# A change to a kernel

A Trainium2 kernel in Tile for eight cores. Each change is traced through the code before it is run; then its result is given, and at the end why.

## The inputs

From the reference program:

~~~python
D_MODEL = 1024
BATCH = 1
SEQ = 512
DEPTH = 2
N_MIXERS = 2
EPS = 1e-6
LRU_WIDTH = 1280
LRU_BLOCKS = 10
LRU_BLOCK_W = LRU_WIDTH // LRU_BLOCKS
LRU_CONV = 4
LRU_C = 8.0
N_HEADS = 16
HEAD_DIM = 64
N_KV = 4
GROUP = N_HEADS // N_KV
N_BRANCH = 3
CMP_BLOCK = 32
CMP_STRIDE = 16
CMP_HIDDEN = 256
SEL_BLOCK = 64
N_SELECT = 8
WINDOW = 512
Q_BLOCK = 64
FORCED_BONUS = 1e4
NEG = -1e30
Q_COLS = N_HEADS * HEAD_DIM
KV_COLS = 2 * N_KV * HEAD_DIM
NSA_IN = Q_COLS + N_BRANCH * KV_COLS + N_BRANCH * N_HEADS
D_FF = 3072
FFN_CONV = 3
kernel_name = "hybrid_rglru_nsa_convffn"
~~~

The reference program's inputs, by name, type and shape, before any split over the cores:

~~~text
x: bfloat16 [1, 512, 1024]
lru_norm_g: bfloat16 [1, 1024]
lru_w_in: bfloat16 [1, 1024, 2560]
lru_conv_w: bfloat16 [1, 4, 1280]
lru_conv_b: bfloat16 [1, 1280]
lru_gate_w: bfloat16 [1, 2, 10, 128, 128]
lru_gate_b: bfloat16 [1, 2, 1280]
lru_a_param: bfloat16 [1, 1280]
lru_w_out: bfloat16 [1, 1280, 1024]
nsa_norm_g: bfloat16 [1, 1024]
nsa_w_in: bfloat16 [1, 1024, 2608]
nsa_cmp_pos: bfloat16 [1, 2, 32, 64]
nsa_cmp_w1: bfloat16 [1, 2, 2048, 256]
nsa_cmp_b1: bfloat16 [1, 2, 256]
nsa_cmp_w2: bfloat16 [1, 2, 256, 64]
nsa_w_out: bfloat16 [1, 1024, 1024]
ffn_norm_g: bfloat16 [2, 1024]
ffn_w_in: bfloat16 [2, 1024, 6144]
ffn_conv_w: bfloat16 [2, 3, 3072]
ffn_conv_b: bfloat16 [2, 3072]
ffn_w_out: bfloat16 [2, 3072, 1024]
final_norm_g: bfloat16 [1024]
~~~

## The kernel

This version passes the check below.

~~~python
from contextlib import ExitStack
import numpy as np
import ml_dtypes
import concourse.bass as bass
import concourse.tile as tile
from concourse import mybir
BF = mybir.dt.bfloat16
F32 = mybir.dt.float32
A = mybir.AluOpType
AF = mybir.ActivationFunctionType
X = mybir.AxisListType.X
GROUPS = [list(range(8))]
ALLC = ("core_a", "core_b", "hbm")
S = 512
N = 256
EPS = 1e-6
NEG = -1e30
bf16 = ml_dtypes.bfloat16
def input_shard_spec():
    return {
        "lru_w_out": (None, None, ALLC),
        "nsa_norm_g": (None, ALLC),
        "ffn_norm_g": (None, ALLC),
        "final_norm_g": (ALLC,),
        "nsa_w_out": (None, None, ALLC),
        "ffn_conv_w": (None, None, ALLC),
        "ffn_conv_b": (None, ALLC),
        "ffn_w_out": (None, None, ALLC),
    }
def _consts():
    ident = np.eye(128, dtype=np.float32)
    t = np.arange(128)
    tri = np.where(t[None, :] > t[:, None], NEG, 0.0)
    cm = np.zeros((128, 4, 32))
    for qt in range(4):
        tok = qt * 128 + t
        end = 16 * np.arange(32) + 31
        cm[:, qt, :] = np.where(end[None, :] <= tok[:, None], 0.0, NEG)
    cb = np.concatenate([tri, cm.reshape(128, 128)], axis=1).astype(bf16)
    pos = np.arange(S)
    hi, lo = 2 * (pos // 2), pos % 2
    one, zero = np.ones(S), np.zeros(S)
    kaug = np.concatenate([np.stack([one, zero, zero, hi, lo, hi, lo]),
                           np.stack([zero, one, zero, hi, lo, hi, lo])]).astype(bf16)
    b = np.arange(32)
    chi, clo, z32 = 16 * b, np.full(32, 15.5), np.zeros(32)
    caug = np.stack([z32, z32, z32 + 1, chi, clo, chi, clo]).astype(bf16)
    slopes = (2.0 ** (-8.0 * np.arange(1, 17) / 16)).astype(np.float32)
    shi = slopes.astype(bf16).astype(np.float32)
    slo = slopes - shi
    z = np.zeros(16)
    qa = np.stack([z, z, z, shi, shi, slo, slo], axis=1)
    qaug = np.repeat(qa[:, :, None], S, axis=2).astype(bf16)
    return ident.astype(bf16), cb, kaug, caug, np.ascontiguousarray(qaug.reshape(112, S))
def kernel(tc, ins, outs):
    E = mybir.EngineType
    with tc.manual_schedule(engines={E.PE, E.Activation, E.DVE, E.Pool, E.SP}):
        _body(tc, ins, outs)
def _body(tc, ins, outs):
    nc = tc.nc
    out = outs[0]
    pe, ve, sc, gp, sy = nc.tensor, nc.vector, nc.scalar, nc.gpsimd, nc.sync
    sc.preload_act_table_set("natural_log_exp_and_others")
    pidp = gp.partition_id()
    idn, cbn, kaugn, caugn, qaugn = _consts()
    id_d, cb_d = nc.inline_tensor(idn, name="idn"), nc.inline_tensor(cbn, name="cbn")
    ka_d, ca_d, qa_d = (nc.inline_tensor(kaugn, name="kan"), nc.inline_tensor(caugn, name="can"),
                        nc.inline_tensor(qaugn, name="qan"))
    es = ExitStack()
    W = es.enter_context(tc.sbuf_pool(name="W", bufs=1))
    R = es.enter_context(tc.sbuf_pool(name="R", bufs=1))
    wk = es.enter_context(tc.sbuf_pool(name="wk", bufs=2))
    ps = es.enter_context(tc.psum_pool(name="ps", bufs=1))
    def MM(shape=(128, N), dt=F32, tag="mm", name="mm"):
        return ps.tile(list(shape), dt, tag=tag, bufs=6 if tag == "mm" else 2, name=name)
    identt = W.tile([128, 128], BF, name="identt")
    cb = W.tile([128, 256], BF, name="cb")
    cf = W.tile([128, 257], F32, name="cf")
    ident = identt[:]
    tri, cmask = cb[:, 0:128], cb[:, 128:256].rearrange("p (q b) -> p q b", q=4)
    identf, onesf, valid = cf[:, 0:128], cf[:, 128:256], cf[:, 256:257]
    lwx = W.tile([128, 8, 256], BF, name="lwx")
    lwy = W.tile([128, 8, 256], BF, name="lwy")
    gw = W.tile([128, 2, 2, 128], BF, name="gw")
    lwo = W.tile([128, 10, 128], BF, name="lwo")
    fwi = [[W.tile([128, 8, 384], BF, name=f"fwi{h}") for h in range(2)], None]
    fwo = [W.tile([128, 8, 3, 128], BF, name="fwo"), None]
    wq = W.tile([128, 8, 128], BF, name="wq")
    wk12 = W.tile([128, 8, 2, 64], BF, name="wk12")
    wkv0 = W.tile([128, 8, 2, 64], BF, name="wkv0")
    wv12 = W.tile([128, 8, 134], BF, name="wv12")
    wg48 = W.tile([128, 8, 48], BF, name="wg48")
    nwo = W.tile([128, 8, 128], BF, name="nwo")
    w1 = [W.tile([128, 16, 256], BF, name=f"w1{kv}") for kv in range(2)]
    w2 = W.tile([128, 2, 2, 64], BF, name="w2")
    onesb = W.tile([128, 1], BF, name="onesb")
    mhalf = W.tile([128, 2], F32, name="mhalf")
    gcol = W.tile([128, 12], F32, name="gcol")
    fcw = W.tile([128, 2, 4, 3], BF, name="fcw")
    fcd = [W.tile([128, 3, 3, 128], BF, name=f"fcd{l}") for l in range(2)]
    fcwf = W.tile([128, 2, 4, 3], F32, name="fcwf")
    apad = W.tile([128, 3, 2 + S], BF, name="apad")
    ru = [[R.tile([128, 8, N], BF, name=f"ru{c}{b}") for b in range(2)] for c in range(2)]
    rh = [[R.tile([128, 8, N], BF, name=f"rh{s}{c}") for c in range(2)] for s in range(3)]
    rs = [[R.tile([128, 8, 2], F32, name=f"rs{s}{c}") for c in range(2)] for s in range(3)]
    rm = [[R.tile([128, 8, N], BF, name=f"rm{c}{i}") for i in range(3)] for c in range(2)]
    ro = [R.tile([128, 8, N], BF, name=f"ro{c}") for c in range(2)]
    x = ins["x"]
    L = es.enter_context(ExitStack())
    lp = L.enter_context(tc.sbuf_pool(name="lp", bufs=1))
    lx = lp
    xt = [lx.tile([128, 1024], BF, name=f"xt{t}") for t in range(4)]
    sy.dma_start(out=xt[0][:], in_=x[0, 0:128, :])
    sy.dma_start(out=identt[:], in_=id_d[:, :])
    sy.dma_start(out=xt[1][:], in_=x[0, 128:256, :])
    grow = lp.tile([12, 128], BF, name="grow")
    prow = lp.tile([8, 256], BF, name="prow")
    sy.dma_start(out=grow[0:8], in_=ins["lru_norm_g"][0].rearrange("(k c) -> k c", k=8))
    for t in (2, 3):
        sy.dma_start(out=xt[t][:], in_=x[0, t * 128:(t + 1) * 128, :])
    pid = sy.partition_id()
    b0 = (pid % 5) * 256
    lwi = ins["lru_w_in"]
    def load_lw(dst, off):
        for kk in range(2):
            sy.dma_start(out=dst[:, kk * 4:(kk + 1) * 4, :],
                         in_=lwi[0, kk * 512:(kk + 1) * 512, bass.ds(b0 + off, 256)].rearrange("(k p) c -> p k c", p=128))
    sy.dma_start(out=prow[4:5], in_=ins["lru_a_param"][0:1, bass.ds(b0, 256)])
    sy.dma_start(out=prow[0:4], in_=ins["lru_conv_w"][0, :, bass.ds(b0, 256)])
    sy.dma_start(out=prow[5:7], in_=ins["lru_gate_b"][0, :, bass.ds(b0, 256)])
    sy.dma_start(out=prow[7:8], in_=ins["lru_conv_b"][0:1, bass.ds(b0, 256)])
    load_lw(lwx, 1280)
    gp.dma_start(out=grow[8:10], in_=ins["ffn_norm_g"][:, :])
    gp.dma_start(out=grow[10:11], in_=ins["nsa_norm_g"][0:1])
    for g in range(2):
        sy.dma_start(out=gw[:, g], in_=ins["lru_gate_w"][0, g, bass.ds((pid % 5) * 2, 2)].rearrange("b c d -> c b d"))
    load_lw(lwy, 0)
    xo = lp.tile([128, 4, 128], BF, name="xo")
    sy.dma_start(out=xo[:], in_=x[0, :, bass.ds(pid * 128, 128)].rearrange("(t p) c -> p t c", p=128))
    sy.dma_start(out=lwo[:], in_=ins["lru_w_out"][0].rearrange("(b p) d -> p b d", p=128))
    def ffn_loads(l):
        res = []
        for kk in range(4):
            for h in range(2):
                dst = fwi[l][h][:, kk * 2:(kk + 1) * 2, :]
                res.append((dst, ins["ffn_w_in"][l, kk * 256:(kk + 1) * 256, bass.ds(pid * 384 + 3072 * h, 384)].rearrange(
                    "(k p) c -> p k c", p=128), dst[0:1, 0, 0:1]))
        for hh in range(4):
            dst = fwo[l][:, hh * 2:hh * 2 + 2]
            res.append((dst.rearrange("p r i d -> p r (i d)"),
                        ins["ffn_w_out"][l, hh * 768:(hh + 1) * 768].rearrange("(r p i) d -> p r (i d)", p=128, i=3),
                        dst[0:1, 0, 0, 0:1]))
        return res
    for dst, src, _ in ffn_loads(0):
        sy.dma_start(out=dst, in_=src)
    for l in range(2):
        sy.dma_start(out=fcw[:, l, 0:3, :], in_=ins["ffn_conv_w"][l].rearrange("k (p i) -> p k i", i=3))
        sy.dma_start(out=fcw[:, l, 3, :], in_=ins["ffn_conv_b"][l].rearrange("(p i) -> p i", i=3))
    sy.dma_start(out=cb[:], in_=cb_d[:, :])
    nwr = ins["nsa_w_in"][0].rearrange("(k p) c -> p k c", p=128)
    g64 = (pid // 2) * 64
    pend = []
    def later(dst, src, mark):
        pend.append((dst, src, mark))
    def load(n=1):
        for _ in range(n):
            if pend:
                dst, src, mark = pend.pop(0)
                gp.memset(mark, 0.0)
                sy.dma_start(out=dst, in_=src)
    for kk in range(2):
        later(wq[:, 4 * kk:4 * kk + 4], nwr[:, 4 * kk:4 * kk + 4, bass.ds(pid * 128, 128)], wq[0:1, 4 * kk, 0:1])
    later(wg48[:], nwr[:, :, 2560:2608], wg48[0:1, 0, 0:1])
    for br in (1, 2, 0):
        for kv in range(2):
            off = 1024 + 512 * br + 256 * kv
            dst = wkv0[:, :, kv, :] if br == 0 else (wk12[:, :, br - 1, :] if kv == 0 else
                                                    wv12[:, :, (br - 1) * 64:br * 64])
            later(dst, nwr[:, :, bass.ds(g64 + off, 64)], dst[0:1, 0, 0:1])
    for kv in range(2):
        later(w2[:, kv], ins["nsa_cmp_w2"][0, kv].rearrange("(t p) d -> p t d", p=128), w2[0:1, kv, 0, 0:1])
        for j in range(2):
            for ih in range(2):
                dst = w1[kv][64 * j:64 * j + 64, 8 * ih:8 * ih + 8]
                later(dst, ins["nsa_cmp_w1"][0, kv, 1024 * j + 512 * ih:1024 * j + 512 * ih + 512].rearrange(
                    "(i d) h -> d i h", d=64), dst[0:1, 0, 0:1])
    for r in range(2):
        dst = nwo[:, 4 * r:4 * r + 4]
        later(dst, ins["nsa_w_out"][0, 512 * r:512 * r + 512].rearrange("(k p) d -> p k d", p=128), dst[0:1, 0, 0:1])
    for _ in range(3):
        dst, src, _m = pend.pop(0)
        sy.dma_start(out=dst, in_=src)
    shared = [t[:] for s in ru for t in s] + [t[:] for s in rh for t in s] + [t[:] for s in rs for t in s] + \
             [t[:] for s in rm for t in s] + [t[:] for t in ro]
    state = {"i": 0}
    def ag(dst, src, pat="R p f -> S p R f"):
        cc = state["cc"]
        sem = cc.sems[state["i"]]
        state["i"] += 1
        inc = cc.remote_dma_broadcast_einops(dst, src, remote_sem=sem, repeat=pat)
        cc.wait_inc(sem, inc, acquire=[dst])
    warm = lp.tile([128, 512], BF, name="warm", tag="th")
    ve.memset(warm[:], 0.0)
    pw = MM([128, 512], name="pw")
    for _ in range(6):
        pe.matmul(pw[:], warm[:, 0:128], warm[:], start=True, stop=True)
    ve.memset(onesf, 1.0)
    ve.memset(valid, 1.0)
    ve.memset(valid[0:31], 0.0)
    ve.memset(mhalf[:], -0.5)
    ve.memset(onesb[:], 1.0 / 1024)
    xpad = lp.tile([128, 2, 3 + S], BF, name="xpad")
    ve.memset(xpad[:, :, 0:3], 0.0)
    ve.memset(apad[:, :, 0:2], 0.0)
    hs = lp.tile([128, 2, S], F32, name="hs")
    us = [W.tile([128, 2, N], BF, name=f"us{c}") for c in range(2)]
    xT = [lx.tile([128, 8, N], BF, name=f"xT{c}") for c in range(2)]
    gbh = lp.tile([128, 2, 2], F32, name="gbh")
    pcol = lp.tile([128, 2, 8], F32, name="pcol")
    sp = lp.tile([128, 2, 3], F32, name="sp")
    cdiag = lp.tile([128, 2, 4, 128], BF, name="cdiag")
    def gain_cols():
        pg = MM([128, 12], BF, tag="aux", name="pg")
        pe.transpose(pg[:, 0:8], grow[0:8, :], ident[0:8, 0:8])
        ve.tensor_copy(gcol[:, 0:8], pg[:, 0:8])
    def gain_cols2():
        pg = MM([128, 12], BF, tag="aux", name="pg")
        pe.transpose(pg[:, 0:11], grow[0:11, :], ident[0:11, 0:11])
        ve.tensor_copy(gcol[:, 8:11], pg[:, 8:11])
    def lru_cols():
        pp = MM([128, 2, 8], BF, tag="aux", name="pp")
        for b in range(2):
            pe.transpose(pp[:, b, :], prow[:, b * 128:(b + 1) * 128], ident[0:8, 0:8])
        ve.tensor_copy(pcol[:], pp[:])
        ap_ = pcol[:, :, 4]
        ve.scalar_tensor_tensor(sp[:, :, 0], ap_, -1.0, ap_, A.mult, A.max)
    def lru_cols2():
        ap_ = pcol[:, :, 4]
        sc.activation(sp[:, :, 1], sp[:, :, 0], AF.Exp, scale=-1.0)
        sc.activation(sp[:, :, 1], sp[:, :, 1], AF.Ln, bias=1.0)
        for k in range(4):
            gp.tensor_scalar(cdiag[:, 1, k, :], ident, pcol[:, 1, k:k + 1], None, A.mult)
        for k in range(4):
            ve.tensor_scalar(cdiag[:, 0, k, :], ident, pcol[:, 0, k:k + 1], None, A.mult)
    def lru_cols3():
        gp.tensor_scalar(gbh[:], pcol[:, :, 5:7], 0.5, None, A.mult)
        ap_ = pcol[:, :, 4]
        gp.tensor_scalar(sp[:, :, 2], ap_, -1.0, 0.0, A.mult, A.max)
        gp.tensor_tensor(sp[:, :, 2], sp[:, :, 2], sp[:, :, 1], A.add)
        gp.tensor_scalar(sp[:, :, 2], sp[:, :, 2], -4.0, None, A.mult)
    ssx = [lp.tile([128, 2], F32, name=f"ssx{c}") for c in range(2)]
    rcx = [lp.tile([128, 2], F32, name=f"rcx{c}") for c in range(2)]
    def x_tr(c):
        pts = [MM([128, 4, N], BF, name="ptx") for _ in range(2)]
        for t in range(2):
            for d in range(8):
                pe.transpose(pts[d // 4][:, d % 4, t * 128:(t + 1) * 128], xt[2 * c + t][:, d * 128:(d + 1) * 128], ident)
        return pts
    def x_ev(c, pts):
        for d in range(4):
            sc.activation(xT[c][:, d, :], pts[0][:, d, :], AF.Identity, scale=gcol[:, d:d + 1])
            ve.tensor_scalar(xT[c][:, 4 + d, :], pts[1][:, d, :], gcol[:, 4 + d:5 + d], None, A.mult)
    def junk(c):
        return av[c][:].bitcast(BF).rearrange("p b n -> p (b n)")
    def x_sq_act(c):
        sc.activation(junk(0), xt[2 * c][:], AF.Square, scale=1.0 / 32, accum_out=ssx[c][:, 0:1])
    def x_sq_ve(c):
        ve.scalar_tensor_tensor(junk(1), xt[2 * c + 1][:], 1.0 / 1024, xt[2 * c + 1][:], A.mult, A.mult,
                                accum_out=ssx[c][:, 1:2])
    def x_rs(c):
        gp.tensor_scalar(ssx[c][:], ssx[c][:], EPS, None, A.add)
        gp.tensor_tensor(rcx[c][:], ssx[c][:], mhalf[:], A.pow)
    def diag_bc(rc):
        dgs = []
        for t in range(2):
            dg = wk.tile([128, 128], F32, name="dg", bufs=4)
            ve.tensor_scalar(dg[:], identf, rc[:, t:t + 1], None, A.mult)
            dgs.append(dg)
        return dgs
    def mm_bc(dgs):
        pb = MM(tag="aux", name="pb")
        for t in range(2):
            pe.matmul(pb[:, t * 128:(t + 1) * 128], onesf, dgs[t][:], start=True, stop=True)
        rb = wk.tile([128, N], F32, name="rb")
        sc.activation(rb[:], pb[:], AF.Copy)
        return rb
    def post_h(pout, hprev, hnew, c, st, gi, sq_dve=False):
        o = c * N
        ve.tensor_tensor(hnew[:, o:o + N], pout[:], hprev[:, o:o + N], A.add)
        hg = wk.tile([128, N], BF, name="hg")
        ve.tensor_scalar(hg[:], hnew[:, o:o + N], gcol[:, gi:gi + 1], None, A.mult)
        ag(rh[st][c][:], hg[:])
        sq = wk.tile([128, N], BF, name="sq")
        if sq_dve:
            ve.tensor_tensor(sq[:], hnew[:, o:o + N], hnew[:, o:o + N], A.mult)
        else:
            sc.activation(sq[:], hnew[:, o:o + N], AF.Square)
        return sq
    def send_ss(sq, c, st):
        pss = MM([128, 2], tag="aux", name="pss")
        for t in range(2):
            pe.matmul(pss[:, t:t + 1], sq[:, t * 128:(t + 1) * 128], onesb[:], start=True, stop=True)
        sss = wk.tile([128, 2], F32, name="sss")
        ve.tensor_scalar(sss[:], pss[:], EPS / 8, None, A.add)
        ag(rs[st][c][:], sss[:])
    def rstd_col(st, c):
        s1 = wk.tile([128, 2], F32, name="s1")
        ve.tensor_reduce(s1[:], rs[st][c][:].rearrange("p r t -> p t r"), X, A.add)
        rc = wk.tile([128, 2], F32, name="rc")
        gp.tensor_tensor(rc[:], s1[:], mhalf[:], A.pow)
        return rc
    def two_chunks(outp, hprev, hnew, st, gi, steps):
        pa = MM(name="po")
        outp[0](pa, 0, outp[1])
        sqa = post_h(pa, hprev, hnew, 0, st, gi)
        load(2)
        pb_ = MM(name="po")
        outp[2](pb_, 0, outp[1] // 2)
        send_ss(sqa, 0, st)
        outp[2](pb_, outp[1] // 2, outp[1])
        sqb = post_h(pb_, hprev, hnew, 1, st, gi)
        load(2)
        rca = rstd_col(st, 0)
        dga = diag_bc(rca)
        steps(sqb, rca, dga)
    def lru_out(c):
        def f(p, lo, hi):
            order = [(r, b) for b in range(2) for r in range(5)]
            for n in range(lo, hi):
                r, b = order[n]
                pe.matmul(p[:], lwo[:, 2 * r + b, :], ru[c][b][:, r, :], start=(n == 0), stop=(n == 9))
        return f
    def ffn_out(l, c):
        def f(p, lo, hi):
            for n in range(lo, hi):
                i, r = n // 8, n % 8
                pe.matmul(p[:], fwo[l][:, r, i, :], rm[c][i][:, r, :], start=(n == 0), stop=(n == 23))
        return f
    def nsa_out(c):
        def f(p, lo, hi):
            for r in range(lo, hi):
                pe.matmul(p[:], nwo[:, r, :], ro[c][:, r, :], start=(r == 0), stop=(r == 7))
        return f
    def proj(w, c, b):
        p = MM(name="plx")
        for k in range(8):
            pe.matmul(p[:], w[:, k, b * 128:(b + 1) * 128], xT[c][:, k, :], start=(k == 0), stop=(k == 7))
        return p
    xc = [[lp.tile([128, N], BF, name=f"xc{c}{b}") for b in range(2)] for c in range(2)]
    tg = [lp.tile([128, 2, 2, N], F32, name=f"tg{c}") for c in range(2)]
    av = [lp.tile([128, 2, N], F32, name=f"LL{c}") for c in range(2)]
    vv = [lp.tile([128, 2, N], F32, name=f"vv{c}") for c in range(2)]
    bx = [lp.tile([128, 2, N], BF, name=f"bx{c}") for c in range(2)]
    yb = [None, None]
    def x_evac(c, pxs, rb):
        o = c * N
        for b in range(2):
            ve.tensor_tensor(xpad[:, b, 3 + o:3 + o + N], pxs[b][:], rb[:], A.mult)
    def conv_b(c, b):
        o = c * N
        pc = MM(name="pc")
        for k in range(4):
            pe.matmul(pc[:], cdiag[:, b, k, :], xpad[:, b, o + k:o + k + N], start=(k == 0), stop=(k == 3))
        if c == 0:
            sc.activation(xc[c][b][:], pc[:], AF.Identity, bias=pcol[:, b, 7:8])
        else:
            ve.tensor_scalar(xc[c][b][:], pc[:], pcol[:, b, 7:8], None, A.add)
    LLt = av
    pgs = {}
    def gate_mm(c, b):
        pgt = MM([128, 2, N], name="pgt")
        for g in range(2):
            pe.matmul(pgt[:, g, :], gw[:, g, b, :], xc[c][b][:], start=True, stop=True)
        pgs[c, b] = pgt
    def gate_r(c, b):
        sc.activation(tg[c][:, b, 0, :], pgs[c, b][:, 0, :], AF.Tanh, scale=0.5, bias=gbh[:, b, 0:1])
        ve.tensor_scalar(LLt[c][:, b], tg[c][:, b, 0, :], 1.0, sp[:, b, 2:3], A.add, A.mult)
    def gate_i(c, b):
        sc.activation(tg[c][:, b, 1, :], pgs[c, b][:, 1, :], AF.Tanh, scale=0.5, bias=gbh[:, b, 1:2])
    def gate_ev(c, b):
        gate_r(c, b)
        gate_i(c, b)
    ths = [lp.tile([128, 2, N], F32, name=f"th{c}") for c in range(2)]
    tiny = lp.tile([128, 1], F32, name="tiny")
    ve.memset(tiny[:], 1e-36)
    def gates2(c):
        sc.activation(ths[c][:], LLt[c][:], AF.Tanh, scale=-1.0)
        for b in range(2):
            gp.tensor_scalar(tg[c][:, b, 1, :], tg[c][:, b, 1, :], 0.5, 0.5, A.mult, A.add)
            gp.tensor_tensor(bx[c][:, b], tg[c][:, b, 1, :], xc[c][b][:], A.mult)
    def gates3(c):
        sc.activation(vv[c][:], LLt[c][:], AF.Exp, scale=2.0)
        sc.activation(av[c][:], LLt[c][:], AF.Exp)
        ve.scalar_tensor_tensor(vv[c][:], vv[c][:], 1.0, ths[c][:], A.add, A.mult)
    def gates4(c):
        sc.activation(vv[c][:], vv[c][:], AF.Ln, bias=tiny[:])
        sc.activation(vv[c][:], vv[c][:], AF.Exp, scale=0.5)
    def y_evac(c, pys, rb):
        yb[c] = lp.tile([128, 2, N], BF, name=f"yb{c}", tag=f"xt{c}")
        for b in range(2):
            ve.tensor_tensor(yb[c][:, b], pys[b][:], rb[:], A.mult)
    def warm_up(n):
        pw = MM([128, 512], tag="aux", name="pw")
        for _ in range(n):
            pe.matmul(pw[:], warm[:, 0:128], warm[:], start=True, stop=True)
    ve.tensor_copy(identf, ident)
    x_sq_act(0)
    pts = x_tr(0)
    x_sq_ve(0)
    x_sq_act(1)
    gain_cols()
    x_rs(0)
    ptsb = x_tr(1)
    x_ev(0, pts)
    lru_cols()
    dga = diag_bc(rcx[0])
    lru_cols2()
    x_ev(1, ptsb)
    warm_up(3)
    pxs = [proj(lwx, 0, 0)]
    rba = mm_bc(dga)
    lru_cols3()
    sc.activation(junk(0), xt[3][:], AF.Square, scale=1.0 / 32, accum_out=ssx[1][:, 1:2])
    sc.preload_act_table_set("gelu_apprx_tanh_and_others")
    pxs.append(proj(lwx, 0, 1))
    x_evac(0, pxs, rba)
    x_rs(1)
    pxb = [proj(lwx, 1, 0)]
    conv_b(0, 0)
    conv_b(0, 1)
    dgb = diag_bc(rcx[1])
    rbb = mm_bc(dgb)
    gate_mm(0, 0)
    gate_ev(0, 0)
    pxb.append(proj(lwx, 1, 1))
    gate_mm(0, 1)
    x_evac(1, pxb, rbb)
    gate_ev(0, 1)
    gates2(0)
    sc.preload_act_table_set("natural_log_exp_and_others")
    conv_b(1, 0)
    conv_b(1, 1)
    gate_mm(1, 0)
    gate_mm(1, 1)
    gates3(0)
    gates4(0)
    sc.preload_act_table_set("gelu_apprx_tanh_and_others")
    pys = [proj(lwy, 0, b) for b in range(2)]
    pys2 = [proj(lwy, 1, b) for b in range(2)]
    h = wk.tile([128, S], F32, name="h")
    ph = MM([128, 4, 128], BF, tag="aux", name="ph")
    for t in range(4):
        pe.transpose(ph[:, t, :], xo[:, t, :], ident)
    gys = []
    mus = vv
    def gelu_y(c):
        gy = lp.tile([128, 2, N], BF, name="gy", tag=f"xt{2 + c}")
        sc.activation(gy[:], yb[c][:], AF.Gelu_apprx_tanh)
        gys.append(gy)
    cc1 = es.enter_context(ExitStack())
    state["cc"] = cc1.enter_context(tc.collective(replica_groups=GROUPS, shared_outs=shared, sems=len(shared)))
    def scan(c, b):
        o = c * N
        ve.tensor_tensor_scan(hs[:, b, o:o + N], av[c][:, b], mus[c][:, b],
                              0.0 if c == 0 else hs[:, b, o - 1:o], A.mult, A.add)
    def u_send(c, b):
        o = c * N
        ve.tensor_tensor(us[c][:, b, :], hs[:, b, o:o + N], gys[c][:, b], A.mult)
        ag(ru[c][b][:], us[c][:, b, :])
    gp.tensor_copy(fcwf[:], fcw[:])
    y_evac(0, pys, rba)
    ve.tensor_tensor(mus[0][:], mus[0][:], bx[0][:], A.mult)
    scan(0, 0)
    scan(0, 1)
    gelu_y(0)
    u_send(0, 0)
    u_send(0, 1)
    load(2)
    warm_up(11)
    gate_r(1, 0)
    gate_r(1, 1)
    gate_i(1, 0)
    gate_i(1, 1)
    gates2(1)
    y_evac(1, pys2, rbb)
    for i in range(3):
        for k in range(3):
            ve.tensor_scalar(fcd[0][:, i, k, :], ident, fcwf[:, 0, k, i:i + 1], None, A.mult)
    gain_cols2()
    ve.tensor_copy(h[:].rearrange("p (t c) -> p t c", t=4), ph[:])
    h1 = wk.tile([128, S], F32, name="h")
    pa = MM(name="po")
    lru_out(0)(pa, 0, 10)
    sc.preload_act_table_set("natural_log_exp_and_others")
    gates3(1)
    sqa = post_h(pa, h, h1, 0, 0, 8, sq_dve=True)
    warm_up(4)
    send_ss(sqa, 0, 0)
    load(2)
    gates4(1)
    sc.preload_act_table_set("gelu_apprx_tanh_and_others")
    gelu_y(1)
    warm_up(5)
    ve.tensor_tensor(mus[1][:], mus[1][:], bx[1][:], A.mult)
    scan(1, 0)
    u_send(1, 0)
    scan(1, 1)
    u_send(1, 1)
    load(3)
    L.close()
    late = es.enter_context(tc.sbuf_pool(name="late", bufs=1))
    posr = late.tile([16, 2, 2, 64], BF, name="posr")
    b1r = late.tile([4, 128], BF, name="b1r")
    QT = [late.tile([71, S], BF, name=f"QT{h_}") for h_ in range(2)]
    KT = [late.tile([71, S], BF, name=f"KT{h_}") for h_ in range(2)]
    KC = late.tile([71, 32], BF, name="KC")
    C2 = [late.tile([128, 16 + S], BF, name=f"C2{kv}") for kv in range(2)]
    b1c = late.tile([128, 4], F32, name="b1c")
    V = late.tile([128, 4, 2, 65], BF, name="V")
    gts = late.tile([128, 4, 6], F32, name="gts")
    hbc = late.tile([128, 4, 1], F32, name="hbc")
    HID = late.tile([128, 4, 32], BF, name="HID")
    VC = [late.tile([32, 65], BF, name=f"VC{c}") for c in range(2)]
    osend = [late.tile([128, N], BF, name=f"osend{c}") for c in range(2)]
    gfb = late.tile([128, 128], BF, name="gfb")
    def late_smalls():
        for h_ in range(2):
            sy.dma_start(out=QT[h_][64:71, :], in_=qa_d[bass.ds(pid * 14 + 7 * h_, 7), :])
            sy.dma_start(out=KT[h_][64:71, :], in_=ka_d[7 * h_:7 * h_ + 7, :])
        sy.dma_start(out=KC[64:71, :], in_=ca_d[:, :])
        for kv in range(2):
            sy.dma_start(out=posr[:, kv], in_=ins["nsa_cmp_pos"][0, kv].rearrange("(j i) d -> i j d", j=2))
        sy.dma_start(out=b1r[:], in_=ins["nsa_cmp_b1"][0].rearrange("k (t c) -> (k t) c", c=128))
        sy.dma_start(out=gfb[:], in_=ins["final_norm_g"].rearrange("(o c) -> o c", o=1).to_broadcast([128, 128]))
    def ffn_stage(l, st, hooks, loads=((0, 0, 0), (0, 0, 0))):
        rb = [None, None]
        def H(c, n):
            for f in hooks.get((c, n), ()):
                r = f()
                if r is not None:
                    rb[c] = r
        for c in range(2):
            o = c * N
            src = rh[st][c]
            def mm(hf, i):
                p = MM(name="pf")
                for k in range(8):
                    pe.matmul(p[:], fwi[l][hf][:, k, i::3], src[:, k, :], start=(k == 0), stop=(k == 7))
                return p
            def ap(i, p):
                ve.tensor_tensor(apad[:, i, 2 + o:2 + o + N], p[:], rb[c][:], A.mult)
            def conv_g(i):
                pc = MM(name="pfc")
                for k in range(3):
                    pe.matmul(pc[:], fcd[l][:, i, k, :], apad[:, i, o + k:o + k + N], start=(k == 0), stop=(k == 2))
                gl = wk.tile([128, N], BF, name="gl", bufs=3)
                sc.activation(gl[:], pc[:], AF.Gelu_apprx_tanh, bias=fcwf[:, l, 3, i:i + 1])
                return gl
            def fin(i, p, gl):
                bb = wk.tile([128, N], BF, name="bb")
                ve.tensor_tensor(bb[:], p[:], rb[c][:], A.mult)
                m = wk.tile([128, N], BF, name="m", bufs=4)
                ve.tensor_tensor(m[:], gl[:], bb[:], A.mult)
                ag(rm[c][i][:], m[:])
                load(loads[c][i])
            a0 = mm(0, 0)
            H(c, 0)
            a1 = mm(0, 1)
            H(c, 1)
            ap(0, a0)
            b_0 = mm(1, 0)
            H(c, 2)
            ap(1, a1)
            g0 = conv_g(0)
            a2 = mm(0, 2)
            H(c, 3)
            g1 = conv_g(1)
            H(c, 3.5)
            fin(0, b_0, g0)
            b_1 = mm(1, 1)
            ap(2, a2)
            H(c, 4)
            g2 = conv_g(2)
            fin(1, b_1, g1)
            b_2 = mm(1, 2)
            H(c, 5)
            fin(2, b_2, g2)
    late_smalls()
    box = {}
    def lru_b(lo, hi):
        if lo == 0:
            box["p"] = MM(name="po")
        lru_out(1)(box["p"], lo, hi)
        if hi == 10:
            box["sq"] = post_h(box["p"], h, h1, 1, 0, 8)
    def rs0(c):
        box["dg", c] = diag_bc(rstd_col(0, c))
    ffn_stage(0, 0, {(0, 0): [lambda: rs0(0)], (0, 1): [lambda: mm_bc(box["dg", 0]), lambda: lru_b(0, 5)],
                     (0, 2): [lambda: lru_b(5, 10)], (0, 3.5): [lambda: send_ss(box["sq"], 1, 0)],
                     (1, 0): [lambda: rs0(1)], (1, 1): [lambda: mm_bc(box["dg", 1])]}, loads=((0, 2, 2), (0, 0, 0)))
    fwi[1] = [W.tile([128, 8, 384], BF, name=f"fwi{h_}") for h_ in range(2)]
    fwo[1] = W.tile([128, 8, 3, 128], BF, name="fwo")
    def cmp_prep():
        pb1 = MM([128, 36], BF, tag="aux", name="pb1")
        pe.transpose(pb1[:, 32:36], b1r[:], ident[0:4, 0:4])
        for kv in range(2):
            pe.transpose(pb1[:, kv * 16:kv * 16 + 16], posr[:, kv].rearrange("i j d -> i (j d)"), ident[0:16, 0:16])
        ve.tensor_copy(b1c[:], pb1[:, 32:36])
        for kv in range(2):
            ve.tensor_copy(C2[kv][:, 0:16], pb1[:, kv * 16:kv * 16 + 16])
        for br in range(3):
            gp.tensor_copy(wv12[:, :, 128 + 2 * br:130 + 2 * br], wg48[:, :, bass.ds(pidp * 2 + 16 * br, 2)])
        gp.memset(V[:, :, :, 64:65], 1.0)
        for c in range(2):
            gp.memset(VC[c][:, 64:65], 1.0)
    def p_q(c, rb):
        o = c * N
        pq = MM(name="pq")
        for k in range(8):
            pe.matmul(pq[:], wq[:, k, :], rh[1][c][:, k, :], start=(k == 0), stop=(k == 7))
        return pq
    def e_q(c, pq, rb):
        o = c * N
        for h_ in range(2):
            ve.scalar_tensor_tensor(QT[h_][0:64, o:o + N], pq[64 * h_:64 * h_ + 64, :], 0.125,
                                    rb[64 * h_:64 * h_ + 64, :], A.mult, A.mult)
    def p_k(c, w):
        pk = MM(name="pk")
        for k in range(8):
            pe.matmul(pk[:], w[:, k].rearrange("p b d -> p (b d)"), rh[1][c][:, k, :], start=(k == 0), stop=(k == 7))
        return pk
    def e_k(c, pk, rb):
        o = c * N
        for h_ in range(2):
            ve.tensor_tensor(KT[h_][0:64, o:o + N], pk[64 * h_:64 * h_ + 64, :], rb[64 * h_:64 * h_ + 64, :], A.mult)
    def e_kv0(c, p0, rb):
        o = c * N
        for kv in range(2):
            sl = slice(64 * kv, 64 * kv + 64)
            ve.tensor_tensor(C2[kv][0:64, 16 + o:16 + o + N], p0[sl, :], rb[sl, :], A.mult)
            lo = 16 if c == 0 else 0
            sc.activation(C2[kv][64:128, o + lo:o + N], C2[kv][0:64, o + lo + 16:o + N + 16], AF.Copy)
    def p_v(c, rc):
        for t in range(2):
            qt = 2 * c + t
            pv = MM([128, 134], name="pv")
            for k in range(8):
                pe.matmul(pv[:], rh[1][c][:, k, t * 128:(t + 1) * 128], wv12[:, k, :], start=(k == 0), stop=(k == 7))
            sc.activation(V[:, qt, :, 0:64], pv[:, 0:128].rearrange("p (b d) -> p b d", b=2), AF.Identity,
                          scale=rc[:, t:t + 1])
            sc.activation(gts[:, qt, :], pv[:, 128:134], AF.Identity, scale=rc[:, t:t + 1])
        g = gts[:, 2 * c:2 * c + 2, :]
        sc.activation(g, g, AF.Tanh, scale=0.5)
    def gate_fin(c):
        g = gts[:, 2 * c:2 * c + 2, :]
        ve.tensor_scalar(g, g, 0.5, 0.5, A.mult, A.add)
        if c == 0:
            ve.tensor_scalar(gts[:, 0, 0:2], gts[:, 0, 0:2], valid, None, A.mult)
    def cmp_mm(c):
        pc = MM([128, 4, 16], tag="aux", name="pcm")
        for kv in range(2):
            for t in range(2):
                for i in range(16):
                    pe.matmul(pc[:, kv * 2 + t, :], w1[kv][:, i, t * 128:(t + 1) * 128],
                              C2[kv][:, 256 * c + i:256 * c + i + 241:16], start=(i == 0), stop=(i == 15),
                              skip_group_check=True)
        return pc
    def cmp_act(c, pc):
        nn, nb0 = (15, 0) if c == 0 else (16, 15)
        if c == 0:
            ve.tensor_tensor(hbc[:, :, 0], pc[:, :, 0], b1c[:], A.add)
        z = wk.tile([128, 4, 16], F32, name="cz")
        z2 = wk.tile([128, 4, 16], F32, name="cz2")
        zz, y = z[:, :, 0:nn], z2[:, :, 0:nn]
        ve.tensor_tensor(zz, pc[:, :, 16 - nn:16], hbc[:].to_broadcast([128, 4, nn]), A.add)
        ve.tensor_tensor(y, zz, zz, A.mult)
        ve.tensor_scalar(y, y, 0.044715, 1.0, A.mult, A.add)
        ve.tensor_tensor(y, y, zz, A.mult)
        sc.activation(y, y, AF.Tanh, scale=0.7978845608028654)
        units["cmp", c] = y, zz
    def cmp_act2(c):
        nn, nb0 = (15, 0) if c == 0 else (16, 15)
        y, zz = units["cmp", c]
        ve.scalar_tensor_tensor(HID[:, :, nb0:nb0 + nn], y, 1.0, zz, A.add, A.mult)
    def cmp_fin(c):
        nn, nb0 = (15, 0) if c == 0 else (16, 15)
        pkc = MM([64, 32], tag="aux", name="pkc")
        for t in range(2):
            pe.matmul(pkc[:, 0:nn], w2[:, 0, t, :], HID[:, t, nb0:nb0 + nn], start=(t == 0), stop=(t == 1))
        ve.tensor_scalar(KC[0:64, nb0:nb0 + nn], pkc[:, 0:nn], 0.5, None, A.mult)
        nv = nb0 + nn
        pvc = MM([32, 64], tag="aux", name="pvc")
        for t in range(2):
            pe.matmul(pvc[0:nv], HID[:, 2 + t, 0:nv], w2[:, 1, t, :], start=(t == 0), stop=(t == 1))
        sc.activation(VC[c][0:nv, 0:64], pvc[0:nv, :], AF.Copy, scale=0.5)
    units = {}
    def busy(ap2, n=1):
        for _ in range(n):
            pe.matmul(ap2, ident, lwx[:].rearrange("p k c -> p (k c)")[:, 0:ap2.shape[1]], start=True, stop=True,
                      skip_group_check=True)
    def u_S(qt, h_):
        q0, Lk = qt * 128, qt * 128 + 128
        qa = QT[h_][:, q0:Lk]
        mn = late.tile([128, 3], BF, name="mn", bufs=4)
        if qt < 2:
            p = MM([128, 2, Lk], name="sn")
            tiles = [p[:, 0, :], p[:, 1, :]]
        else:
            tiles = [MM([128, Lk], name="sn")[:] for _ in range(2)]
        for br in range(2):
            pe.matmul(tiles[br], qa, KT[br][:, 0:Lk], start=True, stop=False, skip_group_check=True)
            pe.matmul(tiles[br][:, q0:Lk], ident, tri, start=False, stop=True, skip_group_check=True)
        if qt < 2:
            ve.tensor_reduce(mn[:, 0:2], p[:], X, A.max, negate=True)
        else:
            for br in range(2):
                ve.tensor_reduce(mn[:, br:br + 1], tiles[br], X, A.max, negate=True)
        units[qt, h_] = mn
    def u_Sc(qt, hs_=(0, 1)):
        q0, nb = qt * 128, 8 * qt + 7
        scm = MM([128, 2, 32], tag="aux", name="scm")
        for h_ in hs_:
            pe.matmul(scm[:, h_, 0:nb], QT[h_][:, q0:q0 + 128], KC[:, 0:nb], start=True, stop=False, skip_group_check=True)
            pe.matmul(scm[:, h_, 0:nb], ident, cmask[:, qt, 0:nb], start=False, stop=True, skip_group_check=True)
        for h_ in hs_:
            ve.tensor_reduce(units[qt, h_][:, 2:3], scm[:, h_, 0:nb], X, A.max, negate=True)
    def u_M(qt, h_):
        mn = units[qt, h_]
        pm = MM([3, 128], BF, tag="aux", name="pm")
        pe.transpose(pm[:], mn[:], ident)
        sc.activation(QT[h_][64:67, qt * 128:(qt + 1) * 128], pm[:], AF.Copy)
    def u_T(qt, h_):
        q0, Lk, nb = qt * 128, qt * 128 + 128, 8 * qt + 7
        qa = QT[h_][:, q0:Lk]
        pT = late.tile([128, 2, 4, 128], BF, name="pT", bufs=3)
        pC = late.tile([32, 128], BF, name="pC", bufs=3)
        if qt < 2:
            p = MM([128, 2, qt + 1, 128], name="st")
            busy(p[:].rearrange("p a b c -> p (a b c)"))
            tiles = [p[:, 0], p[:, 1]]
        else:
            tiles = [MM([128, qt + 1, 128], name="st")[:] for _ in range(2)]
            busy(tiles[0].rearrange("p a b -> p (a b)"))
        for br in range(2):
            for j in range(qt + 1):
                pe.matmul(tiles[br][:, j, :], KT[br][:, j * 128:(j + 1) * 128], qa, start=True, stop=(j < qt),
                          skip_group_check=True)
            pe.matmul(tiles[br][:, qt, :], tri, ident, start=False, stop=True, skip_group_check=True)
            if qt >= 2:
                sc.activation(pT[:, br, 0:qt + 1, :], tiles[br], AF.Exp)
        if qt < 2:
            sc.activation(pT[:, :, 0:qt + 1, :], p[:], AF.Exp)
        ptc = MM([32, 128], tag="aux", name="ptc")
        pe.matmul(ptc[0:nb, :], KC[:, 0:nb], qa, start=True, stop=False)
        pe.matmul(ptc[0:nb, :], cmask[:, qt, 0:nb], ident, start=False, stop=True)
        sc.activation(pC[0:nb, :], ptc[0:nb, :], AF.Exp)
        units[qt, h_] = (pT, pC)
    pos_ = {}
    def u_V(qt, h_):
        pT, pC = units[qt, h_]
        nb = 8 * qt + 7
        if h_ == 0:
            pos_[qt] = MM([128, 2, 3, 65], name="po4", tag="mm")
            busy(pos_[qt][:].rearrange("p a b c -> p (a b c)"))
        po = pos_[qt]
        pe.matmul(po[:, h_, 0, :], pC[0:nb, :], VC[qt // 2][0:nb, :], start=True, stop=True, skip_group_check=True)
        for br in range(2):
            for j in range(qt + 1):
                pe.matmul(po[:, h_, 1 + br, :], pT[:, br, j, :], V[:, j, br, :], start=(j == 0), stop=(j == qt),
                          skip_group_check=True)
    def u_comb(qt):
        po = pos_[qt]
        scl = late.tile([128, 2, 3, 1], F32, name="scl", bufs=2)
        ve.reciprocal(scl[:, :, :, 0], po[:, :, :, 64])
        ve.tensor_tensor(scl[:, :, :, 0], scl[:, :, :, 0], gts[:, qt, :].rearrange("p (b h) -> p h b", b=3), A.mult)
        tm = late.tile([128, 2, 3, 64], F32, name="tm", bufs=2)
        ve.tensor_tensor(tm[:], po[:, :, :, 0:64], scl[:].to_broadcast([128, 2, 3, 64]), A.mult)
        oc = late.tile([128, 2, 64], BF, name="oc", bufs=2)
        with nc.allow_low_precision(reason="a sum of three terms, rounded once to bf16"):
            ve.tensor_reduce(oc[:], tm[:].rearrange("p h b d -> p h d b"), X, A.add)
        units["o", qt] = oc
    def u_o(qt):
        pot = MM([128, 128], BF, tag="aux", name="pot")
        pe.transpose(pot[:], units["o", qt][:].rearrange("p h d -> p (h d)"), ident)
        sc.activation(osend[qt // 2][:, (qt % 2) * 128:(qt % 2) * 128 + 128], pot[:], AF.Copy)
    h3 = wk.tile([128, S], F32, name="h")
    nsa = {}
    def nsa_steps(sqb, rca, dga):
        sc.preload_act_table_set("exp_and_others")
        pq = p_q(0, None)
        send_ss(sqb, 1, 1)
        pend.extend(ffn_loads(1))
        load(2)
        p0 = p_k(0, wkv0)
        rba = mm_bc(dga)
        pk = p_k(0, wk12)
        for i in range(3):
            for k in range(3):
                ve.tensor_scalar(fcd[1][:, i, k, :], ident, fcwf[:, 1, k, i:i + 1], None, A.mult)
        e_kv0(0, p0, rba)
        e_q(0, pq, rba)
        p_v(0, rca)
        e_k(0, pk, rba)
        pc = cmp_mm(0)
        cmp_act(0, pc)
        nsa["rcb"] = rstd_col(1, 1)
        u_S(0, 0)
        u_S(0, 1)
        cmp_act2(0)
        dgb = diag_bc(nsa["rcb"])
        u_S(1, 0)
        pq = p_q(1, None)
        cmp_fin(0)
        u_S(1, 1)
        rbb = mm_bc(dgb)
        p0 = p_k(1, wkv0)
        u_Sc(0)
        u_Sc(1)
        e_q(1, pq, rbb)
        pk = p_k(1, wk12)
        for qt in range(2):
            for h_ in range(2):
                u_M(qt, h_)
        load(2)
        e_kv0(1, p0, rbb)
        u_T(0, 0)
        e_k(1, pk, rbb)
        gate_fin(0)
        u_T(0, 1)
        u_T(1, 0)
        u_S(2, 0)
        u_V(0, 0)
        u_V(0, 1)
        u_comb(0)
        u_T(1, 1)
        pc = cmp_mm(1)
        cmp_act(1, pc)
        u_V(1, 0)
        u_V(1, 1)
        u_comb(1)
        p_v(1, nsa["rcb"])
        u_o(0)
        cmp_act2(1)
        cmp_fin(1)
        u_S(2, 1)
        u_o(1)
        ag(ro[0][:], osend[0][:])
        load(2)
        u_Sc(2)
        u_M(2, 0)
        u_M(2, 1)
        u_S(3, 0)
        u_S(3, 1)
        gate_fin(1)
        u_Sc(3)
        u_T(2, 0)
        u_M(3, 0)
        u_M(3, 1)
        load(2)
        u_T(2, 1)
        u_V(2, 0)
        pa = MM(name="po")
        nsa_out(0)(pa, 0, 8)
        sqa = post_h(pa, h2, h3, 0, 2, 9)
        u_T(3, 0)
        u_V(2, 1)
        send_ss(sqa, 0, 2)
        u_comb(2)
        load(2)
        u_T(3, 1)
        u_V(3, 0)
        u_V(3, 1)
        u_comb(3)
        u_o(2)
    def tail_o():
        u_o(3)
        ag(ro[1][:], osend[1][:])
        nsa["dg"] = diag_bc(rstd_col(2, 0))
        sc.preload_act_table_set("gelu_apprx_tanh_and_others")
        load(99)
    h2 = wk.tile([128, S], F32, name="h")
    cmp_prep()
    two_chunks((ffn_out(0, 0), 24, ffn_out(0, 1)), h1, h2, 1, 10, nsa_steps)
    h3n = late.tile([128, 4, 128], F32, name="h3n")
    def second_collective():
        cc1.close()
        sh = [t[:] for s in rm for t in s] + [t[:] for s in ru for t in s] + [rs[2][1][:]]
        state["cc"] = es.enter_context(tc.collective(replica_groups=GROUPS, shared_outs=sh, sems=11))
        state["i"] = 0
    def out_b():
        p = MM(name="po")
        nsa_out(1)(p, 0, 8)
        nsa["sq"] = post_h(p, h2, h3, 1, 2, 9)
        second_collective()
    def ss_b():
        send_ss(nsa["sq"], 1, 2)
    def rs_b():
        nsa["dgb"] = diag_bc(rstd_col(2, 1))
    def h3_t(t):
        pn = MM([128, 128], tag="aux", name="pn")
        pe.transpose(pn[:], h3[:, t * 128:(t + 1) * 128], identf)
        sc.activation(h3n[:, t, :], pn[:], AF.Copy)
    ffn_stage(1, 2, {(0, 0): [tail_o], (0, 1): [lambda: mm_bc(nsa["dg"])], (0, 3): [out_b], (0, 3.5): [ss_b],
                     (0, 5): [lambda: h3_t(0), lambda: h3_t(1)], (1, 0): [rs_b], (1, 1): [lambda: mm_bc(nsa["dgb"])],
                     (1, 2): [lambda: h3_t(2), lambda: h3_t(3)]})
    def rfin(t):
        return ru[t // 2][t % 2]
    def fin_mm(t):
        c, o = t // 2, (t % 2) * 128
        po = MM([128, 128], name="pof")
        for n in range(24):
            i, r = n // 8, n % 8
            pe.matmul(po[:], rm[c][i][:, r, o:o + 128], fwo[1][:, r, i, :], start=(n == 0), stop=(n == 23))
        return po
    def fin_send(t, po):
        hf = late.tile([128, 128], F32, name="hf", bufs=2)
        ve.tensor_tensor(hf[:], po[:], h3n[:, t, :], A.add)
        sq = late.tile([128, 128], F32, name="sqf", bufs=2)
        sa = late.tile([128, 1], F32, name="sa", bufs=2)
        sc.activation(sq[:], hf[:], AF.Square, scale=1.0 / 32, accum_out=sa[:])
        msg = late.tile([128, 65], F32, name="msg", bufs=4)
        ve.tensor_tensor(msg[:].bitcast(BF)[:, 0:128], hf[:], gfb[:], A.mult)
        ve.tensor_scalar(msg[:, 64:65], sa[:], EPS / 8, None, A.add)
        ag(rfin(t)[:].bitcast(F32)[:, :, 0:65], msg[:])
    rcs = {}
    def recv_a(t):
        s1 = late.tile([128, 1], F32, name="s1f", bufs=2)
        ve.tensor_reduce(s1[:], rfin(t)[:].bitcast(F32)[:, :, 64], X, A.add)
        rcs[t] = late.tile([128, 1], F32, name="rcf", bufs=3)
        gp.tensor_tensor(rcs[t][:], s1[:], mhalf[:, 0:1], A.pow)
    def recv_b(t):
        ob = late.tile([128, 8, 128], BF, name="ob", bufs=3)
        if t == 3:
            ve.tensor_scalar(ob[:, 0:5], rfin(t)[:, 0:5, 0:128], rcs[t][:], None, A.mult)
            sc.activation(ob[:, 5:8], rfin(t)[:, 5:8, 0:128], AF.Identity, scale=rcs[t][:])
        else:
            ve.tensor_scalar(ob[:], rfin(t)[:, :, 0:128], rcs[t][:], None, A.mult)
        sy.dma_start(out=out[0, t * 128:(t + 1) * 128, :], in_=ob[:].rearrange("p r c -> p (r c)"))
    fin_send(0, fin_mm(0))
    fin_send(1, fin_mm(1))
    recv_a(0)
    fin_send(2, fin_mm(2))
    recv_b(0)
    recv_a(1)
    fin_send(3, fin_mm(3))
    recv_b(1)
    recv_a(2)
    recv_a(3)
    recv_b(2)
    recv_b(3)
    es.close()
~~~

## The check

Each version is built for the chip and then run in the instruction-level simulator with its race detector on. The run must end, and the outputs must be finite and agree with the reference within bounds. A version can fail by a data race, a semaphore race, a deadlock, NaN or inf, wrong values, a read of memory that it has not written, or a refusal by the build. The simulator fills memory that was never written with NaN and refuses most reads of bytes that still belong to an earlier tile. Tile gives a tile its slot at its first write; tiles of one tag take their slots in the order in which the code first writes them, while other ready work may be reordered; a deadlock over slots is found when the kernel is built.

## Change 1, to the kernel above

~~~diff
--- before.py
+++ after.py
@@ -125,11 +125,12 @@
         for kk in range(2):
             sy.dma_start(out=dst[:, kk * 4:(kk + 1) * 4, :],
                          in_=lwi[0, kk * 512:(kk + 1) * 512, bass.ds(b0 + off, 256)].rearrange("(k p) c -> p k c", p=128))
-    sy.dma_start(out=prow[4:5], in_=ins["lru_a_param"][0:1, bass.ds(b0, 256)])
-    sy.dma_start(out=prow[0:4], in_=ins["lru_conv_w"][0, :, bass.ds(b0, 256)])
-    sy.dma_start(out=prow[5:7], in_=ins["lru_gate_b"][0, :, bass.ds(b0, 256)])
-    sy.dma_start(out=prow[7:8], in_=ins["lru_conv_b"][0:1, bass.ds(b0, 256)])
     load_lw(lwx, 1280)
+    b0p = (pidp % 5) * 256
+    gp.dma_start(out=prow[4:5], in_=ins["lru_a_param"][0:1, bass.ds(b0p, 256)])
+    gp.dma_start(out=prow[0:4], in_=ins["lru_conv_w"][0, :, bass.ds(b0p, 256)])
+    gp.dma_start(out=prow[5:7], in_=ins["lru_gate_b"][0, :, bass.ds(b0p, 256)])
+    gp.dma_start(out=prow[7:8], in_=ins["lru_conv_b"][0:1, bass.ds(b0p, 256)])
     gp.dma_start(out=grow[8:10], in_=ins["ffn_norm_g"][:, :])
     gp.dma_start(out=grow[10:11], in_=ins["nsa_norm_g"][0:1])
     for g in range(2):
@@ -187,7 +188,7 @@
     for r in range(2):
         dst = nwo[:, 4 * r:4 * r + 4]
         later(dst, ins["nsa_w_out"][0, 512 * r:512 * r + 512].rearrange("(k p) d -> p k d", p=128), dst[0:1, 0, 0:1])
-    for _ in range(3):
+    for _ in range(2):
         dst, src, _m = pend.pop(0)
         sy.dma_start(out=dst, in_=src)
     shared = [t[:] for s in ru for t in s] + [t[:] for s in rh for t in s] + [t[:] for s in rs for t in s] + \
@@ -236,8 +237,6 @@
         ve.scalar_tensor_tensor(sp[:, :, 0], ap_, -1.0, ap_, A.mult, A.max)
     def lru_cols2():
         ap_ = pcol[:, :, 4]
-        sc.activation(sp[:, :, 1], sp[:, :, 0], AF.Exp, scale=-1.0)
-        sc.activation(sp[:, :, 1], sp[:, :, 1], AF.Ln, bias=1.0)
         for k in range(4):
             gp.tensor_scalar(cdiag[:, 1, k, :], ident, pcol[:, 1, k:k + 1], None, A.mult)
         for k in range(4):
@@ -250,16 +249,19 @@
         gp.tensor_scalar(sp[:, :, 2], sp[:, :, 2], -4.0, None, A.mult)
     ssx = [lp.tile([128, 2], F32, name=f"ssx{c}") for c in range(2)]
     rcx = [lp.tile([128, 2], F32, name=f"rcx{c}") for c in range(2)]
-    def x_tr(c):
+    def x_tr(c, mid=None):
         pts = [MM([128, 4, N], BF, name="ptx") for _ in range(2)]
         for t in range(2):
             for d in range(8):
                 pe.transpose(pts[d // 4][:, d % 4, t * 128:(t + 1) * 128], xt[2 * c + t][:, d * 128:(d + 1) * 128], ident)
+            if t == 0 and mid is not None:
+                mid()
         return pts
     def x_ev(c, pts):
-        for d in range(4):
+        for d in range(3):
             sc.activation(xT[c][:, d, :], pts[0][:, d, :], AF.Identity, scale=gcol[:, d:d + 1])
-            ve.tensor_scalar(xT[c][:, 4 + d, :], pts[1][:, d, :], gcol[:, 4 + d:5 + d], None, A.mult)
+        for d in (4, 5, 6, 7, 3):
+            ve.tensor_scalar(xT[c][:, d, :], pts[d // 4][:, d % 4, :], gcol[:, d:d + 1], None, A.mult)
     def junk(c):
         return av[c][:].bitcast(BF).rearrange("p b n -> p (b n)")
     def x_sq_act(c):
@@ -361,10 +363,7 @@
         pc = MM(name="pc")
         for k in range(4):
             pe.matmul(pc[:], cdiag[:, b, k, :], xpad[:, b, o + k:o + k + N], start=(k == 0), stop=(k == 3))
-        if c == 0:
-            sc.activation(xc[c][b][:], pc[:], AF.Identity, bias=pcol[:, b, 7:8])
-        else:
-            ve.tensor_scalar(xc[c][b][:], pc[:], pcol[:, b, 7:8], None, A.add)
+        ve.tensor_scalar(xc[c][b][:], pc[:], pcol[:, b, 7:8], None, A.add)
     LLt = av
     pgs = {}
     def gate_mm(c, b):
@@ -405,20 +404,21 @@
             pe.matmul(pw[:], warm[:, 0:128], warm[:], start=True, stop=True)
     ve.tensor_copy(identf, ident)
     x_sq_act(0)
-    pts = x_tr(0)
+    pts = x_tr(0, gain_cols)
     x_sq_ve(0)
-    x_sq_act(1)
-    gain_cols()
     x_rs(0)
     ptsb = x_tr(1)
     x_ev(0, pts)
+    x_sq_act(1)
     lru_cols()
     dga = diag_bc(rcx[0])
-    lru_cols2()
+    sc.activation(sp[:, :, 1], sp[:, :, 0], AF.Exp, scale=-1.0)
+    sc.activation(sp[:, :, 1], sp[:, :, 1], AF.Ln, bias=1.0)
     x_ev(1, ptsb)
-    warm_up(3)
+    warm_up(2)
     pxs = [proj(lwx, 0, 0)]
     rba = mm_bc(dga)
+    lru_cols2()
     lru_cols3()
     sc.activation(junk(0), xt[3][:], AF.Square, scale=1.0 / 32, accum_out=ssx[1][:, 1:2])
     sc.preload_act_table_set("gelu_apprx_tanh_and_others")
@@ -428,14 +428,14 @@
     pxb = [proj(lwx, 1, 0)]
     conv_b(0, 0)
     conv_b(0, 1)
-    dgb = diag_bc(rcx[1])
-    rbb = mm_bc(dgb)
     gate_mm(0, 0)
     gate_ev(0, 0)
+    dgb = diag_bc(rcx[1])
+    gate_mm(0, 1)
+    rbb = mm_bc(dgb)
+    gate_ev(0, 1)
     pxb.append(proj(lwx, 1, 1))
-    gate_mm(0, 1)
     x_evac(1, pxb, rbb)
-    gate_ev(0, 1)
     gates2(0)
     sc.preload_act_table_set("natural_log_exp_and_others")
     conv_b(1, 0)
@@ -504,6 +504,10 @@
     ve.tensor_tensor(mus[1][:], mus[1][:], bx[1][:], A.mult)
     scan(1, 0)
     u_send(1, 0)
+    box = {}
+    def rs0(c):
+        box["dg", c] = diag_bc(rstd_col(0, c))
+    rs0(0)
     scan(1, 1)
     u_send(1, 1)
     load(3)
@@ -576,28 +580,26 @@
             H(c, 3)
             g1 = conv_g(1)
             H(c, 3.5)
+            ap(2, a2)
             fin(0, b_0, g0)
             b_1 = mm(1, 1)
-            ap(2, a2)
             H(c, 4)
             g2 = conv_g(2)
             fin(1, b_1, g1)
             b_2 = mm(1, 2)
             H(c, 5)
+            H(c, 5.5)
             fin(2, b_2, g2)
     late_smalls()
-    box = {}
     def lru_b(lo, hi):
         if lo == 0:
             box["p"] = MM(name="po")
         lru_out(1)(box["p"], lo, hi)
         if hi == 10:
             box["sq"] = post_h(box["p"], h, h1, 1, 0, 8)
-    def rs0(c):
-        box["dg", c] = diag_bc(rstd_col(0, c))
-    ffn_stage(0, 0, {(0, 0): [lambda: rs0(0)], (0, 1): [lambda: mm_bc(box["dg", 0]), lambda: lru_b(0, 5)],
+    ffn_stage(0, 0, {(0, 0): [lambda: mm_bc(box["dg", 0])], (0, 1): [lambda: lru_b(0, 5)],
                      (0, 2): [lambda: lru_b(5, 10)], (0, 3.5): [lambda: send_ss(box["sq"], 1, 0)],
-                     (1, 0): [lambda: rs0(1)], (1, 1): [lambda: mm_bc(box["dg", 1])]}, loads=((0, 2, 2), (0, 0, 0)))
+                     (0, 5): [lambda: rs0(1)], (1, 0): [lambda: mm_bc(box["dg", 1])]}, loads=((0, 2, 2), (0, 0, 0)))
     fwi[1] = [W.tile([128, 8, 384], BF, name=f"fwi{h_}") for h_ in range(2)]
     fwo[1] = W.tile([128, 8, 3, 128], BF, name="fwo")
     def cmp_prep():
@@ -698,6 +700,9 @@
         for _ in range(n):
             pe.matmul(ap2, ident, lwx[:].rearrange("p k c -> p (k c)")[:, 0:ap2.shape[1]], start=True, stop=True,
                       skip_group_check=True)
+    def idle(n):
+        t = MM([128, 512], name="idle")
+        busy(t[:], n)
     def u_S(qt, h_):
         q0, Lk = qt * 128, qt * 128 + 128
         qa = QT[h_][:, q0:Lk]
@@ -841,12 +846,14 @@
         p_v(1, nsa["rcb"])
         u_o(0)
         cmp_act2(1)
+        idle(2)
         cmp_fin(1)
         u_S(2, 1)
         u_o(1)
         ag(ro[0][:], osend[0][:])
         load(2)
         u_Sc(2)
+        idle(2)
         u_M(2, 0)
         u_M(2, 1)
         u_S(3, 0)
@@ -857,6 +864,7 @@
         u_M(3, 0)
         u_M(3, 1)
         load(2)
+        idle(1)
         u_T(2, 1)
         u_V(2, 0)
         pa = MM(name="po")
@@ -870,12 +878,13 @@
         u_T(3, 1)
         u_V(3, 0)
         u_V(3, 1)
+        nsa["rc"] = rstd_col(2, 0)
         u_comb(3)
         u_o(2)
     def tail_o():
         u_o(3)
         ag(ro[1][:], osend[1][:])
-        nsa["dg"] = diag_bc(rstd_col(2, 0))
+        nsa["dg"] = diag_bc(nsa["rc"])
         sc.preload_act_table_set("gelu_apprx_tanh_and_others")
         load(99)
     h2 = wk.tile([128, S], F32, name="h")
@@ -900,8 +909,8 @@
         pn = MM([128, 128], tag="aux", name="pn")
         pe.transpose(pn[:], h3[:, t * 128:(t + 1) * 128], identf)
         sc.activation(h3n[:, t, :], pn[:], AF.Copy)
-    ffn_stage(1, 2, {(0, 0): [tail_o], (0, 1): [lambda: mm_bc(nsa["dg"])], (0, 3): [out_b], (0, 3.5): [ss_b],
-                     (0, 5): [lambda: h3_t(0), lambda: h3_t(1)], (1, 0): [rs_b], (1, 1): [lambda: mm_bc(nsa["dgb"])],
+    ffn_stage(1, 2, {(0, 0): [tail_o, lambda: mm_bc(nsa["dg"])], (0, 2): [out_b], (0, 3.5): [ss_b],
+                     (0, 5): [lambda: h3_t(0), lambda: h3_t(1)], (0, 5.5): [rs_b], (1, 0): [lambda: mm_bc(nsa["dgb"])],
                      (1, 2): [lambda: h3_t(2), lambda: h3_t(3)]})
     def rfin(t):
         return ru[t // 2][t % 2]
~~~

### Trace

1. The diff, hunk by hunk.
 - The four `prow` loads go from `sy` to `gp`, indexed by `b0p` from `pidp`.
 - The direct pops from `pend` go from 3 to 2.
 - The Exp and Ln of `sp[:, :, 1]` leave `lru_cols2`.
 - `x_tr` gains `mid`; `x_ev` moves d=3 from ScalarE to VectorE.
 - `conv_b` always evacuates on VectorE.
 - The prologue is reordered: `gain_cols`, `x_sq_act(1)`, `lru_cols2`, `dgb`, `gate_mm(0, 1)`; `warm_up(3)` becomes 2.
 - `rs0(0)` and `box` move before `L.close()`.
 - In `ffn_stage`, `ap(2, a2)` moves up and hook 5.5 is added; the hook tables change.
 - `idle(n)` is added: PSUM tag "mm", one bank, three calls.
 - `rstd_col(2, 0)` moves into `nsa_steps`; `tail_o` uses `nsa["rc"]`.
 - Stage 1 moves `mm_bc` to (0, 0), `out_b` to (0, 2), `rs_b` to (0, 5.5).

2. `prow` on `gp`. `pidp = gp.partition_id()` precedes the loads, and `pidp % 5` gives the same 256-column offset as before. The rows 4, 0:4, 5:7 and 7 are all still written before `lru_cols` transposes `prow`. There is no cast, since both sides are as before, and plain copies are legal from GpSimd. Closed.

3. The pops. `pend` holds, in order: `wq` 2, `wg48` 1, six kv pieces, then per kv one `w2` and four `w1` (10), then `nwo` 2. That is 21. With three popped, 18 remained; with two popped, 19 remain and `wg48` is first among them. Does each entry still load before its first reader in the code?
 - Loads before `nsa_steps`: `load(2)` after `u_send(0, 1)`, `load(2)` after `send_ss(sqa, 0, 0)`, `load(3)`, then (0, 2, 2) in `ffn_stage(0, ...)`, then `load(2)` twice in `two_chunks`. Running totals: 2, 4, 7, 11, 15.
 - `wg48` is load 1, and `cmp_prep` reads it after load 11. It is written in time.
 - The kv pieces are loads 2 to 7, before the projections. The `w2`/`w1` entries are loads 8 to 17.
 - In `nsa_steps` the first `load(2)` reaches 17, ahead of `cmp_mm(0)`, so `w1` is just complete.
 - `nwo` is loads 18 and 19; the `load(2)` after the `u_M` loop reaches 19, ahead of `nsa_out(0)`. Those readers close.

4. The entries appended by `pend.extend(ffn_loads(1))` follow at 20 onward. Their order is `for kk in range(4): for h in range(2)`: kk0h0, kk0h1, kk1h0, kk1h1, kk2h0, kk2h1, kk3h0, kk3h1, then four `fwo` pieces. So kk3h0, the write of `fwi[1][0][:, 6:8, :]`, is the seventh, load 26.
 - `nsa_steps` calls `load(2)` five times: after `send_ss(sqb, 1, 1)`, after the `u_M` loop, after `ag(ro[0]...)`, after `u_M(3, 1)`, and after `u_comb(2)`. The total goes 15, 17, 19, 21, 23, 25.
 - The diff adds no `load` call. The next one is `load(99)` in `tail_o`.
 - `tail_o` is the hook (0, 0) of `ffn_stage(1, 2, ...)`. There the lines are `a0 = mm(0, 0)` and then `H(c, 0)`. So `mm(0, 0)` is issued with 25 loads made.

5. What does `mm(0, 0)` read? `fwi[l][hf][:, k, i::3]` with l=1, hf=0, i=0, k from 0 to 7. At k=0,1 it reads load 20, at k=2,3 load 22, at k=4,5 load 24. At k=6 and 7 it reads load 26, which is issued only afterwards.
 - Under the earlier count there were 18 entries, so kk3h0 was number 18+7=25, exactly covered by 25. The removed pop shifts it by one, and the margin was zero.

6. Could other lines write those bytes under that tile? `fwi[1] = [W.tile(..., name=f"fwi{h_}")...]` makes fresh tiles of the layer 0 names in a `bufs=1` pool, so the slot is that of `fwi[0][0]`. The only writers are the `ffn_loads(1)` DMAs and the `gp.memset(mark, 0.0)` in `load`, one element each, the latter issued with the same late load. So rows 6:8 of the new tile have no write before the read. The bytes still hold the layer 0 weights of the earlier tile. Dependencies are drawn from accesses in code order, so the later DMA is ordered after this matmul, not before it.

7. The remaining places, briefly. `lru_cols2` now comes after `proj(lwx, 0, 0)` and still before `conv_b(0, 0)`, which first reads `cdiag`. The Exp and Ln write `sp[:, :, 1]` after `lru_cols` writes `sp[:, :, 0]` and before `lru_cols3` reads it. `x_ev` covers d = 0,1,2 and 4,5,6,7,3: all eight columns. `conv_b` on VectorE reads one PSUM input and a [128,1] pointer scalar and writes SBUF, a legal form.

8. PSUM slots. Between `conv_b(0, 0)` and `x_evac(1, ...)`, tag "mm" holds `pxb[0]`, the two conv tiles, two `pgt` tiles and `pxb[1]`, six tiles for its six slots; `conv_b` tiles are freed by their VectorE evacuation. `idle` takes [128, 512] fp32, 2 KiB, one bank, and reads `ident` and `lwx`, both written; nobody reads it, so its slot frees after the matmuls.

9. Waits on remote data. `rs0(1)` at (0, 5) reads `rs[0][1]`, sent at (0, 3.5) by every core. `rstd_col(2, 0)` before `u_comb(3)` reads `rs[2][0]`, sent earlier in `nsa_steps`. `rs_b` at 5.5 follows `ss_b` at 3.5. `out_b` at (0, 2) follows the send of `ro[1]` in `tail_o`, and `second_collective` still precedes the first `fin`. `dg` has four slots with at most four live. No cycle appears.

10. Weighing: the prologue, the hooks and the slots close. The load count does not: on every schedule `mm(0, 0)` of layer 1 reads k=6 and 7 of `fwi[1][0]` before their load 26 exists. The bytes belong to the layer 0 tile, and the simulator refuses such a read, so that refusal is expected ahead of any comparison of values.

Verdict before the run: it reads memory that it has not written, or goes out of bounds (chance of passing: 3 in 100).

### Result

The version read memory that it had not written, or went out of bounds.

~~~text
concourse.bass_interp.WorkerFailure: Worker process crashed during simulation: 3 (exit code 1), 4 (exit code 1), 5 (exit code 1), 6 (exit code 1), 8 (exit code 1)
Worker 3 raised RuntimeError: Attempt to read data for sbuf tensor fwi0_903 (id: 159) accessed memory that's potentially conflicting with
- fwi0_118 (line 86, id: 13)
(The other workers' errors are in this exception's `raised`, and on stderr.)
~~~

## Trying a fix

Steps 4 to 6 found this. The printed error is worker 3's: the read of fwi0_903 is mm(0, 0) of layer 1 at k=6, whose load 26 comes later; fwi0_118 (line 86) is the layer 0 tile. One more load before tail_o is needed; the other workers' texts are not printed.

~~~diff
--- before.py
+++ after.py
@@ -875,5 +875,5 @@
         send_ss(sqa, 0, 2)
         u_comb(2)
-        load(2)
+        load(3)
         u_T(3, 1)
         u_V(3, 0)
~~~

The total at the end of nsa_steps becomes 26, so all rows of fwi[1][0] are written before mm(0, 0). Load 27 onward still comes from load(99), ahead of mm(1, 0) and the fwo readers. No tile or byte is added, and layer 0's readers of that slot are long past. What remains is a fault of the moved hooks or idle tiles that this one hid; none shows in the slot and send order. Chance of passing: 88 in 100.

The patched version passed the check.

The run confirms the cure: load 26 now comes before `mm(0, 0)` in the code, and the check passes; the patched version was not run on a chip. The change stays whole, `range(2)` included. The margin is again zero, and the memset and DMA of load 26 no longer wait in the code for `tail_o`. The printed error names only the two tiles; that the read is `mm(0, 0)` at k=6 comes from the count. Calling `load(99)` at the end of `nsa_steps` would be another place by the same count. No run tested the change's other hunks alone.

## Why change 1 failed

The rule that decides is the check's own: the simulator refuses most reads of bytes that still belong to an earlier tile, this matmul's among them. A tile takes its slot at its first write, but the rows still unwritten remain the earlier tile's. Before the change the 25 loads made by then just covered the last piece of `fwi[1][0]`; nothing else protected the matmul.

A chip would be harmed: by the code, the matmul would multiply with layer 0 weights and give wrong values (not run).

The trace in hindsight. Steps 3 to 6 decided it, and they hold: the queue's length, the loads made before the matmul, the piece it reads, and the earlier owner of the bytes. The patched version, which differs from the failing one only in one more load, passes the check with the rest of the change in place. For the simulator that settles what steps 2 and 7 to 9 closed: `prow` on `gp`, the reordered prologue, the `idle` slots and the moved hooks.

To carry over. When a change takes one item out of an early batch of loads and leaves it to a shared queue, recount the queue against every later `load` call, and compare the number reached before each first read with the number of the entry that writes it.
